# A change to a kernel

A Trainium2 kernel in raw Bass. Each change is traced through the code before it is run; then its result is given, and at the end why.

## The inputs

From the reference program:

~~~python
D_MODEL = 1024
BATCH = 1
SEQ = 2048
DEPTH = 2
CHUNK = 64
D_MIX = D_MODEL
HEAD_DIM = 64
ATT_WIDTH = D_MIX // 2
ATT_HEADS = ATT_WIDTH // HEAD_DIM
ATT_KV_HEADS = ATT_HEADS // 4
ATT_GROUP = ATT_HEADS // ATT_KV_HEADS
KV_WIDTH = ATT_KV_HEADS * HEAD_DIM
WINDOW = 128
WINDOW_CHUNKS = WINDOW // CHUNK
POOL_WIDTH = D_MIX // 4
POOL_WINDOWS = (2, 4, 8, 16)
POOL_GROUPS = len(POOL_WINDOWS)
POOL_GROUP_DIM = POOL_WIDTH // POOL_GROUPS
RET_WIDTH = D_MIX // 4
RET_HEADS = RET_WIDTH // HEAD_DIM
ROPE_BASE = 10000.0
IN_SIZES = (ATT_WIDTH, KV_WIDTH, KV_WIDTH, POOL_WIDTH, RET_WIDTH, RET_WIDTH, RET_WIDTH, RET_WIDTH)
D_IN = sum(IN_SIZES)
IN_SPLITS = [int(s) for s in np.cumsum(IN_SIZES)[:-1]]
N_EXPERTS = 32
N_EXPERT_GROUPS = 8
EXPERTS_PER_GROUP = N_EXPERTS // N_EXPERT_GROUPS
TOP_K = 2
D_EXPERT = D_MODEL // 2
EPS = 1e-6
kernel_name = "hybrid_swa_pool_retention_grouped_moe"
_drawn_inputs = setup_inputs
def setup_inputs(seed: int = 0) -> dict:
    key = jax.random.key(seed)
    ks = jax.random.split(key, 16)
    f32 = jnp.float32
    n = lambda k, shape, sc: jax.random.normal(k, shape, f32) * sc
    return {
        "x": n(ks[0], (BATCH, SEQ, D_MODEL), 1.0),
        "norm_mix": 1.0 + n(ks[1], (DEPTH, D_MODEL), 0.1),
        "w_in": n(ks[2], (DEPTH, D_MODEL, D_IN), D_MODEL ** -0.5),
        "q_norm": 1.0 + n(ks[3], (DEPTH, HEAD_DIM), 0.1),
        "k_norm": 1.0 + n(ks[4], (DEPTH, HEAD_DIM), 0.1),
        "sinks": n(ks[5], (DEPTH, ATT_HEADS), 0.5),
        "pool_w": n(ks[6], (DEPTH, POOL_GROUPS, POOL_GROUP_DIM, POOL_GROUP_DIM), POOL_GROUP_DIM ** -0.5),
        "pool_scale": 1.0 + n(ks[7], (DEPTH, POOL_WIDTH), 0.1),
        "w_out": n(ks[8], (DEPTH, D_MIX, D_MODEL), 0.5 * D_MIX ** -0.5),
        "norm_ffn": 1.0 + n(ks[9], (DEPTH, D_MODEL), 0.1),
        "router_w": n(ks[10], (D_MODEL, N_EXPERTS), D_MODEL ** -0.5),
        "router_b": n(ks[11], (N_EXPERTS,), 0.01),
        "w_gate": n(ks[12], (DEPTH, N_EXPERTS, D_MODEL, D_EXPERT), D_MODEL ** -0.5),
        "w_up": n(ks[13], (DEPTH, N_EXPERTS, D_MODEL, D_EXPERT), D_MODEL ** -0.5),
        "w_down": n(ks[14], (DEPTH, N_EXPERTS, D_EXPERT, D_MODEL), 0.5 * D_EXPERT ** -0.5),
    }
def setup_inputs(seed=0):
    import zlib
    import numpy as np
    out = dict(_drawn_inputs(seed))
    spreads = {}
    factors = {'sinks': 6.636}
    for name, (base, spread) in spreads.items():
        noise = np.random.default_rng([zlib.crc32(name.encode()), seed]).standard_normal(out[name].shape)
        drawn = base * np.exp(spread * noise) if base else spread * noise
        out[name] = __import__('jax').numpy.asarray(drawn.astype(out[name].dtype))
    for name, factor in factors.items():
        out[name] = (out[name] * factor).astype(out[name].dtype)
    return out
~~~

## The kernel

This version passes the check below. Parts that the changes do not touch are left out, as marked.

~~~python
from contextlib import ExitStack
import numpy as np
import concourse.bass as bass
from concourse import mybir
P = 128
SEQ, D, DEPTH = 2048, 1024, 2
TILES = SEQ // P
DC = D // P
DIN = 2048
HD = 64
QW, KVW, UW, RW = 512, 128, 256, 256
Q0, K0, V0 = 0, QW, QW + KVW
# ... lines 13 to 15 left out
NE, DE = 32, 512
FC = DE // P
NT = 168
NT1 = NT - P
WIDTHS = (112, 128, 144, NT)
ROUNDS = -(-SEQ // NT)
STRIDE = ROUNDS * NT
PADS = 256
EPS = 1e-6
BIG = 1e30
ARENA = 25024
WINDOWS = (2, 4, 8, 16)
# ... lines 28 to 33 stand in the diff
CONSTS = {}
_at = 0
for _name, _n in (("ident", P), ("before", P), ("ones", P), ("causal", P), ("pool_cur", 4 * P),
                  ("pool_first", 4 * P), ("pool_prev", 4 * P), ("gamma", 128), ("rev8", 8),
                  ("rev32", 32), ("slot0", 32), ("thr", ROUNDS), ("token", 1)):
# ... lines 39 to 41 left out
def constant_arrays():
    c = np.zeros((P, NCONST), np.float64)
    def put(name, a):
        at, n = CONSTS[name]
        c[:, at:at + n] = np.asarray(a, np.float64).reshape(P, n)
# ... lines 47 to 51 left out
    cur, first, prev = (np.zeros((P, 4, P)) for _ in range(3))
    for n, w in enumerate(WINDOWS):
        band = (j - i >= 0) & (j - i < w)
        cur[:, n] = band / w - (i == j)
# ... lines 56 to 72 left out
    at = (np.arange(SEQ) % P + 1)[:, None]
    scale = np.concatenate([gamma[None] ** at, gamma[None] ** -at * HD ** -0.5], 1)
# ... lines 75 to 79 left out
def small_parameters(norm_mix, norm_ffn, q_norm, k_norm, sinks, pool_w, pool_scale, router_w, router_b):
# ... lines 81 to 85 left out
    router = np.broadcast_to(router_w.reshape(DC, P, NE).transpose(1, 0, 2).reshape(1, P, DC * NE), (DEPTH, P, DC * NE))
    bias = np.broadcast_to(router_b.reshape(1, 1, NE), (DEPTH, P, NE))
# ... lines 88 to 90 left out
def program(nc, x, small, w_in, w_out, w_gate, w_up, w_down, consts_d, rot_d, pads_d, out):
    hrows = nc.dram_tensor("hrows", (SEQ + PADS, D), F32).ap()
    table = nc.dram_tensor("table", (NE * STRIDE, 2), I32).ap()
    with ExitStack() as ctx:
        def sb(name, cols, dt=F32):
            return ctx.enter_context(nc.sbuf_tensor(name, [P, cols], dt))
        def sem(name):
            return ctx.enter_context(nc.semaphore(name))
        bank = [ctx.enter_context(nc.psum_tensor(f"bank{i}", [P, 512], F32)) for i in range(8)]
        bA, bB, bC, bD, bE, bF, bIP0, bIP1 = bank
        bIP = [bIP0, bIP1]
        cst = sb("cst", NCONST)
        def const(name, p0=0, p1=P):
            at, n = CONSTS[name]
            return cst[p0:p1, at:at + n]
        ident, before, ones, causal = (const(n) for n in ("ident", "before", "ones", "causal"))
# ... lines 107 to 116 stand in the diff
        pw = par[:, 26:154].rearrange("p (j e) -> p j e", j=2)
        pscale = par[:, 154:156]
        rw = par[:, 156:412].rearrange("p (d e) -> p d e", d=DC)
        rb = par[:, 412:444]
        qgs = sb("qgs", 1)
        base = sb("base", 32)
        count = sb("count", 4)
        rounds = sb("rounds", 1, I32)
        tab0 = sb("tab0", 64, I32)
        tab1 = sb("tab1", 64, I32)
        counts = sb("counts", 32, I32)
        cur = [sb(f"cur{b}", 4, I32) for b in range(2)]
        rows_in = [sb(f"rows_in{b}", 2, I32) for b in range(2)]
# ... lines 130 to 186 stand in the diff
        proj_psum, proj_ready = sem("proj_psum"), sem("proj_ready")
        qk_ready, rope_ready, pe_qkrT = sem("qk_ready"), sem("rope_ready"), sem("pe_qkrT")
        qkT_ready, rT_ready, pe_scores = sem("qkT_ready"), sem("rT_ready"), sem("pe_scores")
        neg_max, exp_done, probs_ready = sem("neg_max"), sem("exp_done"), sem("probs_ready")
        inner_ready, pe_h2T, h2T_ready, pe_router = sem("inner_ready"), sem("pe_h2T"), sem("h2T_ready"), sem("pe_router")
        pe_ykv, kvd_read, ysq_ready, z_ready = sem("pe_ykv"), sem("kvd_read"), sem("ysq_ready"), sem("z_ready")
        exp_gate, silu_ready, yc_ready = sem("exp_gate"), sem("silu_ready"), sem("yc_ready")
        pe_pT, pT_ready, pe_lin, pool_ready = sem("pe_pT"), sem("pT_ready"), sem("pe_lin"), sem("pool_ready")
        pe_ycT, ycT_ready, pe_pv, attn_ready = sem("pe_ycT"), sem("ycT_ready"), sem("pe_pv"), sem("attn_ready")
        vw_ready = sem("vw_ready")
        pe_oproj, x_new = sem("pe_oproj"), sem("x_new")
        sumsq_2, h2n_ready = sem("sumsq_2"), sem("h2n_ready")
        exp_router, picks_ready, pe_rank = sem("exp_router"), sem("picks_ready"), sem("pe_rank")
        rank_read = sem("rank_read")
        slots_ready = sem("slots_ready")
        passed = sem("passed")
# ... lines 203 to 208 stand in the diff
        x_adds = sem("x_adds")
        targets_ready = sem("targets_ready")
        block = ctx.enter_context(nc.Block())
        def gu_at(f, k, w):
            n = 2 * f + k
            return (bC, bD, bE)[n // 3][:, (n % 3) * NT:(n % 3) * NT + w]
        def wait_alone(e, s, value):
            e.wait_ge(s, value)
            e.sem_inc(passed, 1)
# ... lines 218 to 227 left out
        def has_next(s):
            return not isinstance(s, int) or s < TILES - 1
# ... lines 230 to 235 left out
        def half_count(l, s, b):
            if isinstance(s, int):
# ... lines 238 to 242 left out
        def rows(t):
            return bass.ds(t * P, P)
        @block.sync
        def _(e):
# ... lines 247 to 249 left out
            with e.Fori(0, DEPTH) as l:
                h0 = e.snap(halves)
                def load_x(dst, full, t):
                    with e.If(l == 0):
                        e.dma_start(dst, x[rows(t), :]).then_inc(full, 16)
                    with e.Else():
                        e.dma_start(dst, out[rows(t), :]).then_inc(full, 16)
                def load_par():
                    e.dma_start(par[:, :], small[bass.ds(l, 1)].rearrange("o p n -> p (o n)")).then_inc(par_full, 16)
# ... lines 259 to 265 stand in the diff
                wait_alone(e, down_done, h0 * 2 + 2)
                with e.If(l == 0):
                    wait_alone(e, x_adds, 1)
                    for k in range(PADS // P):
                        e.dma_start(hrows[SEQ + k * P:SEQ + (k + 1) * P, :], h2n).then_inc(pad_rows, 16)
                        e.dma_start(out[SEQ + k * P:SEQ + (k + 1) * P, :], h2n).then_inc(pad_rows, 16)
                with e.Else():
                    load_par()
                    wait_alone(e, x_adds, h0 * 2 + 1)
                    e.dma_start(xf[0], out[rows(0), :]).then_inc(xf_full[0], 16)
                e.dma_start(win[:, 3], w_in[bass.ds(l, 1), :, 1536:2048].rearrange(
                    "o (d p) c -> p (o d) c", p=P)).then_inc(win_full[3], 16)
                def rest():
                    e.dma_start(wout[:, :, :], w_out[bass.ds(l, 1)].rearrange(
                        "o (d p) c -> p (o d) c", p=P)).then_inc(wout_full, 16)
                    e.dma_start(table.rearrange("(p n) k -> p (n k)", p=P),
                                pads_d.rearrange("(p n) k -> p (n k)", p=P)).then_inc(table_clear, 16)
                def step(s, b, front, back, tail):
                    t0 = l * TILES + s
                    if tail:
                        wait_alone(e, h2n_ready, t0 - 1)
# ... lines 287 to 293 stand in the diff
                        e.dma_start(rt[b].rearrange("p n h d -> p (n h d)"), rot_d[rows(s), :]).then_inc(rt_full[b], 16)
                        if back:
                            wait_alone(e, hn_ready, t0)
                        if has_next(s):
                            load_x(xf[1 - b], xf_full[1 - b], s + 1)
                        if tail:
                            wait_alone(e, x_stored, (t0 - 1) * 16)
                        load_x(xr[b], xr_full[b], s)
                    if front and not back:
                        rest()
# ... lines 304 to 321 stand in the diff
                with e.Fori(0, R) as r:
                    h = e.snap(halves)
                    wait_alone(e, x_adds, h * 2 + 1)
                    def expert(i, half, b):
                        n = h * 2 + i
                        slot = i * STRIDE + r * NT
                        wait_alone(e, gu_done, n * 2 + 2)
                        e.dma_start(tab0[:, :].rearrange("p (e k) -> p e k", k=2)[:, bass.ds(i, 1)].rearrange("p o k -> p (o k)"),
                                    table[bass.ds(slot, P), :]).then_inc(tab_full[b], 16)
                        e.dma_start(tab1[0:NT1, :].rearrange("p (e k) -> p e k", k=2)[:, bass.ds(i, 1)].rearrange("p o k -> p (o k)"),
# ... lines 332 to 341 stand in the diff
            e.wait_ge(x_stored, DEPTH * TILES * 16)
            e.wait_ge(h_stored, DEPTH * TILES * 16)
            e.wait_ge(table_clear, DEPTH * 16)
            e.wait_ge(pad_rows, PADS // P * 32)
        @block.gpsimd
        def _(e):
            e.memset(h2n, 0.0)
            for k in range(2):
                e.memset(v0w[k], 0.0)
                e.memset(upv[k], 0.0)
            e.memset(kTr, 0.0)
            e.drain().then_inc(x_adds, 1)
            halves = e.alloc_register("pool_halves")
            e.reg_mov(halves, 0)
            with e.Fori(0, DEPTH) as l:
                wait_alone(e, table_clear, (l + 1) * 16)
                def step(s, b, front, back, tail):
                    t0 = l * TILES + s
                    o = 1 - b
                    if back:
                        wait_alone(e, silu_ready, t0)
                        wait_alone(e, z_ready, t0)
                        e.tensor_tensor(yc.rearrange("p (j a e) -> p a j e", j=2, a=2), z,
                                        sg.rearrange("p (j a e) -> p a j e", j=2, a=2), ALU.mult).then_inc(yc_ready, 1)
                    if tail:
                        wait_alone(e, slots_ready, t0 - 1)
                        for k in range(2):
                            e.indirect_dma_start(
                                table, bass.IndirectOffsetOnAxis(ap=sloti[b][:, k:k + 1].bitcast(U32), axis=0),
                                pay[b][:, 2 * k:2 * k + 2], None).then_inc(slots_written, 16)
                    if front:
                        wait_alone(e, proj_ready, t0 * 4 + 3)
                        wait_alone(e, rt_full[b], half_count(l, s, b))
                        src = proj[b][:, RQ0:RQ0 + 512].rearrange("p (h k d) -> p h k d", h=8, k=2)
                        dst = rk.rearrange("p (h k d) -> p h k d", h=8, k=2)
# ... lines 377 to 387 left out
                        e.tensor_copy(upv[b][96:128, :], proj[b][96:128, U0:U0 + UW]).then_inc(rope_ready, 1)
# ... lines 389 to 393 left out
                        e.tensor_copy(v0w[o][64:128, :], proj[b][64:128, V0:V0 + KVW]).then_inc(vw_ready, 1)
                        e.drain()
                    if tail:
                        wait_alone(e, slots_written, (t0 - 1) * 32)
                        e.nop().then_inc(slots_free, 1)
# ... lines 399 to 403 left out
                with e.Fori(0, R):
# ... lines 405 to 407 left out
                    def gather(i, half, b):
                        wait_alone(e, tab_full[b], (h + half + 1) * 32)
# ... lines 410 to 414 left out
                        e.indirect_dma_start(xg[0:NT1, 1, :], None, hrows, bass.IndirectOffsetOnAxis(
                            ap=rows_in[b][0:NT1, 1:2].bitcast(U32), axis=0)).then_inc(gathered, 16)
# ... lines 417 to 419 left out
                    def add(n, b, following=None):
                        wait_alone(e, y_read, n * 4 + 1)
# ... lines 422 to 430 left out
                        e.drain().then_inc(x_adds, 1)
# ... lines 432 to 448 left out
        def _(e):
# ... lines 450 to 454 left out
            with e.Fori(0, DEPTH) as l:
                e.wait_ge(par_full, (l + 1) * 16)
                def sumsq_front(s, b):
                    e.wait_ge(xf_full[b], half_count(l, s, b))
                    a(squares, xf[b], ACT.Square, accum_out=stat[:, 0:1]).then_inc(sumsq_f, 1)
                sumsq_front(0, 0)
                def step(s, b, front, back, tail):
                    t0 = l * TILES + s
                    o = 1 - b
                    if back:
# ... lines 465 to 468 left out
                        a(kTr[:, :, o, :], bD[:, 0:256].rearrange("p (g n) -> p g n", g=2), ACT.Copy,
                          scale=kg).then_inc(qkT_ready, 1)
                        e.wait_ge(proj_ready, t0 * 4)
                        a(eg, proj[o][:, RG0:RG0 + RW], ACT.Exp, scale=-1.0).then_inc(exp_gate, 1)
                    if front:
# ... lines 474 to 477 left out
                        a(proj[b][:, 0:512], bIP0[:, :], ACT.Copy).then_inc(proj_ready, 1)
                    if back:
                        e.wait_ge(neg_max, t0)
                        for k in range(2):
                            for g in range(4):
                                n = 4 * k + g
                                a(pr[:, k, g], (bC, bD)[k][:, g * P:(g + 1) * P], ACT.Exp, bias=stat[:, 16 + n:17 + n],
                                  scale=1.0, accum_out=stat[:, 24 + n:25 + n])
                        a(stat[:, 40:48], stat[:, 32:40], ACT.Exp).then_inc(exp_done, 1)
                    if front:
                        e.wait_ge(proj_psum, t0 * 4 + 2)
                        a(proj[b][:, 512:1024], bIP1[:, :], ACT.Copy).then_inc(proj_ready, 1)
                    if tail:
                        e.wait_ge(pe_router, t0 - 1)
                        a(es, bA[:, 0:32], ACT.Exp, scale=-1.0).then_inc(exp_router, 1)
# ... lines 493 to 497 left out
                    if front:
                        e.wait_ge(proj_psum, t0 * 4 + 3)
                        a(proj[b][:, 1024:1536], bIP0[:, :], ACT.Copy).then_inc(proj_ready, 1)
                    if back:
                        e.wait_ge(pe_pT, t0)
                        for k in range(2):
                            a(prT[:, k].rearrange("p g n -> p (g n)"), (bC, bD)[k][:, :], ACT.Copy)
                        e.drain().then_inc(pT_ready, 1)
                        e.wait_ge(pe_lin, t0)
                        for j in range(2):
                            a(mixT[:, 4 + j], bB[:, j * P:(j + 1) * P], ACT.Copy, scale=pscale[:, j:j + 1])
                        e.drain().then_inc(pool_ready, 1)
                    if front:
                        e.wait_ge(proj_psum, t0 * 4 + 4)
                        a(proj[b][:, 1536:2048], bIP1[:, :], ACT.Copy).then_inc(proj_ready, 1)
                    if back:
                        e.wait_ge(pe_pv, t0)
                        a(mixT[:, 0:4].rearrange("p j n -> p (j n)"), bF[:, :], ACT.Copy).then_inc(attn_ready, 1)
                        e.wait_ge(x_new, t0 * 2)
                        a(squares, xr[o], ACT.Square, accum_out=stat[:, 4:5]).then_inc(sumsq_2, 1)
                steps(e, step)
# ... lines 519 to 549 stand in the diff
        def _(e):
            v = nc.vector
            e.nop().then_inc(rank_read, 1)
            e.nop().then_inc(slots_free, 2)
# ... lines 554 to 559 stand in the diff
                w = dst.shape[1]
                val, y, t = newton[:, 0:w], newton[:, 16:16 + w], newton[:, 32:32 + w]
                v.tensor_scalar(val, src, 1.0 / n, EPS, ALU.mult, ALU.add)
                e.drain()
                v.tensor_scalar(t.bitcast(I32), val.bitcast(I32), 1, None, ALU.logical_shift_right)
                e.drain()
                v.tensor_scalar(y.bitcast(I32), t.bitcast(I32), -1.0, float(0x5f3759df), ALU.mult, ALU.add)
                e.drain()
                for k in range(3):
                    v.tensor_tensor(t, y, y, ALU.mult)
                    e.drain()
                    v.scalar_tensor_tensor(out=t, in0=t, scalar=-0.5, in1=val, op0=ALU.mult, op1=ALU.mult)
                    e.drain()
                    v.scalar_tensor_tensor(out=dst if k == 2 else y, in0=t, scalar=1.5, in1=y, op0=ALU.add, op1=ALU.mult)
                    e.drain()
            def bc(ap, shape):
                return ap.to_broadcast(shape)
            def norm_front(l, s):
                e.wait_ge(sumsq_f, l * TILES + s + 1)
                rstd(stat[:, 1:2], stat[:, 0:1], D)
            e.wait_ge(consts_full, 16)
            with e.Fori(0, DEPTH) as l:
# ... lines 582 to 586 left out
                def hn_of(s, b):
                    norm_front(l, s)
                    v.tensor_scalar(hn, xf[b], stat[:, 1:2], None, ALU.mult).then_inc(hn_ready, 1)
# ... lines 590 to 595 left out
                e.wait_ge(x_adds, e.snap(halves) * 2 + 1)
                hn_of(0, 0)
                def step(s, b, front, back, tail):
# ... lines 599 to 602 left out
                    if back:
                        e.wait_ge(pe_qkrT, t0)
                        v.tensor_copy(rT.rearrange("p j n -> p (j n)"), bE[:, :]).then_inc(rT_ready, 1)
# ... lines 606 to 631 left out
                    if back:
# ... lines 633 to 637 left out
                        v.tensor_tensor(sg, eg, proj[o][:, RG0:RG0 + RW], ALU.mult).then_inc(silu_ready, 1)
# ... lines 639 to 643 left out
                        v.tensor_tensor(pr.rearrange("p a g n -> p (a g) n"), pr.rearrange("p a g n -> p (a g) n"),
                                        bc(stat[:, 24:32].unsqueeze(2), [P, 8, P]), ALU.mult).then_inc(probs_ready, 1)
# ... lines 646 to 660 left out
                    if back:
                        e.wait_ge(pe_ycT, t0)
                        v.tensor_copy(mixT[:, 6:8].rearrange("p j n -> p (j n)"), bE[:, 0:256]).then_inc(ycT_ready, 1)
# ... lines 664 to 683 left out
                    if back:
                        for k in range(2):
# ... lines 686 to 689 left out
                            v.tensor_tensor(xr[o][:, cols], xr[o][:, cols], bIP[k][:, :], ALU.add).then_inc(x_new, 1)
# ... lines 691 to 698 left out
                        v.tensor_scalar(h2n, xr[o], stat[:, 5:6], None, ALU.mult).then_inc(h2n_ready, 1)
# ... lines 700 to 708 left out
                def route(l, s, b):
# ... lines 710 to 738 left out
                    v.tensor_tensor(pick, oh1, oh2, ALU.add).then_inc(picks_ready, 1)
# ... lines 740 to 747 left out
                def place(l, s, b):
# ... lines 749 to 759 left out
                    v.tensor_tensor_reduce(junk, oh1, slots, 1.0, 0.0, ALU.mult, ALU.add, slotf[:, 0:1])
                    e.drain()
                    v.tensor_tensor_reduce(junk, oh2, slots, 1.0, 0.0, ALU.mult, ALU.add, slotf[:, 1:2])
                    e.drain().then_inc(rank_read, 1)
                    v.tensor_copy(sloti[b][:, :], slotf).then_inc(slots_ready, 1)
                v.tensor_copy(tok[:, :], bc(const("token"), [P, 2]))
                e.drain()
                steps(e, step)
                v.tensor_tensor(base[:, :], base[:, :], const("slot0"), ALU.subtract)
# ... lines 769 to 772 left out
                v.tensor_scalar(junk[:, 0:ROUNDS], const("thr"), count[:, 0:1], None, ALU.is_lt)
                e.drain()
                v.tensor_reduce(count[:, 1:2], junk[:, 0:ROUNDS], X, ALU.add)
                e.drain()
                v.tensor_copy(rounds[:, :], count[:, 1:2]).then_inc(rounds_ready, 1)
                R = read_rounds(e, l)
                with e.Fori(0, R):
                    h = e.snap(halves)
# ... lines 781 to 800 stand in the diff
        def _(e):
            halves = e.alloc_register("pe_halves")
            e.reg_mov(halves, 0)
            mm = nc.tensor.matmul
            def tr(dst, src, m=P):
                return nc.tensor.transpose(dst, src, ident[0:m, 0:m])
            e.wait_ge(consts_full, 16)
            with e.Fori(0, DEPTH) as l:
                e.wait_ge(y_read, e.snap(halves) * 8 + 1)
                e.wait_ge(par_full, (l + 1) * 16)
                def step(s, b, front, back, tail):
                    t0 = l * TILES + s
                    o = 1 - b
                    first = isinstance(s, int) and s == 1
                    def chunk(n, part=(0, DC)):
# ... lines 816 to 853 left out
                    if back:
                        e.wait_ge(qkT_ready, t0)
                        for g in range(2):
                            for c in range(2):
                                for a in range(2):
                                    ph = slice(64 * a, 64 * a + 64)
                                    q = qT[ph, g, c].rearrange("p j n -> p (j n)")
                                    at = (2 * g + c) * P
                                    dst = (bC, bD)[a]
# ... lines 863 to 886 left out
                    if back:
# ... lines 888 to 893 left out
                        for g in range(4):
                            ph = slice(64 * (g % 2), 64 * (g % 2) + 64)
                            dst = bB[ph, 256 + P * (g // 2):256 + P * (g // 2) + P]
# ... lines 897 to 905 left out
                        for a in range(2):
                            for j in range(2):
                                ph = slice(64 * a, 64 * a + 64)
                                dst = (bE, bF)[a][:, 64 * j:64 * j + 64]
# ... lines 910 to 930 left out
                    if back:
                        e.wait_ge(pT_ready, t0)
                        e.wait_ge(vw_ready, t0)
                        for a in range(2):
                            ph = slice(64 * a, 64 * a + 64)
                            for g in range(2):
                                for c in range(2):
                                    val = (v0w[o] if c == 0 else proj[o][:, V0:V0 + KVW])[:, 64 * g:64 * g + 64]
                                    dst = bF[ph, :].rearrange("p (j n) -> p j n", j=4)[:, 2 * g:2 * g + 2, 64 * c:64 * c + 64]
                                    i = mm(dst, val, prT[:, a, 2 * g + c], start=True, stop=True)
                        i.then_inc(pe_pv, 1)
                    if tail:
                        e.wait_ge(picks_ready, t0 - 1)
                        mm(bA[:, 32:64], before, pick, start=True, stop=True)
                        mm(bA[:, 64:96], ones, pick, start=True, stop=True).then_inc(pe_rank, 1)
# ... lines 946 to 970 left out
                with e.Fori(0, R) as r:
                    h = e.snap(halves)
                    seen = e.snap(r * NT)
                    def x_in(n, first, ks=range(4)):
                        if ks[0] == 0:
                            e.wait_ge(gathered, (n + 1) * 32)
                        for k in ks:
                            if k < 2 and not first:
                                e.wait_ge(y_read, (n - 1) * 4 + k)
                            if k >= 2:
                                e.wait_ge(xT_read, n * 4 + k - 1)
                            for j in range(2):
                                d = 2 * k + j
                                at = (bA, bB)[k % 2][:, j * NT:j * NT + NT]
                                tr(at[:, 0:P], xg[:, 0, d * P:(d + 1) * P])
                                i = tr(at[:, P:NT], xg[0:NT1, 1, d * P:(d + 1) * P], NT1)
                            i.then_inc(pe_xT, 1)
                    def y_out(n, ks=range(4)):
                        if ks[0] == 0:
                            e.wait_ge(yT_ready, n)
                        for k in ks:
                            if k >= 2:
                                wait_alone(e, y_read, (n - 1) * 4 + k)
                            m0, m = (0, P) if k < 2 else (P, NT1)
                            for j in range(4):
# ... lines 996 to 1032 stand in the diff
                    def expert(i, half, b):
# ... lines 1034 to 1049 stand in the diff
                    experts(e, expert)
                    y_out(h * 2 + NE)
                    e.reg_add(halves, halves, NE // 2)
_SMALL = ["norm_mix", "norm_ffn", "q_norm", "k_norm", "sinks", "pool_w", "pool_scale", "router_w", "router_b"]
def kernel(**inputs):
# ... lines 1055 to 1058 left out
    arrays = {"x": inputs["x"].reshape(SEQ, D), "small": small_parameters(*(inputs[n] for n in _SMALL))}
    arrays.update((name, inputs[name]) for name in ("w_in", "w_out", "w_gate", "w_up", "w_down"))
# ... lines 1061 to 1064 left out
    out = nc.dram_tensor("out", (SEQ + PADS, D), F32, kind="ExternalOutput").ap()
    program(nc, *args, out)
    r = run_bass_kernel_spmd(nc, [arrays], core_ids=[0]).results[0]["out"]
    return r[:SEQ].reshape(1, SEQ, D)
~~~

## The check

Each version is built for the chip and then run in the instruction-level simulator with its race detector on. The run must end, and the outputs must be finite and agree with the reference within bounds. A version can fail by a data race, a semaphore race, a deadlock, NaN or inf, wrong values, a read of memory that it has not written, or a refusal by the build. The simulator fills memory that was never written with NaN and refuses most reads of bytes that still belong to an earlier tile. The race detector takes semaphore waits and drains, with what follows from them, as order. Queue order serves between TensorE's matmuls and transposes, except in the row-tile case below; on another engine it does not order a compute instruction's write after an earlier compute instruction's read, whatever the distance. It also counts as data races, when nothing orders them, two engines on one PSUM bank and 32-partition quadrant, reads included; two matmuls from different row tiles of one tiling mode into one bank and quadrant; and two Pool instructions in which different Q7 cores both read or both write the same 16 partitions, the cores being counted from each operand's start partition. A wait on an engine's compute instruction covers its earlier compute instructions. Most reads of SBUF or PSUM bytes last written under another tensor's name are refused, padding included.

## Change 1, to the kernel above

~~~diff
--- before.py
+++ after.py
@@ -28,6 +28,7 @@
 F32 = mybir.dt.float32
 I32 = mybir.dt.int32
 U32 = mybir.dt.uint32
+F32R = mybir.dt.float32r
 ALU = mybir.AluOpType
 ACT = mybir.ActivationFunctionType
 X = mybir.AxisListType.X
@@ -107,10 +108,6 @@
         pool_cur = const("pool_cur").rearrange("p (g n) -> p g n", g=4)
         pool_first = const("pool_first").rearrange("p (g n) -> p g n", g=4)
         pool_prev = const("pool_prev").rearrange("p (g n) -> p g n", g=4)
-        wts = sb("wts", 24576)
-        win = wts[:, 0:16384].rearrange("p (n d c) -> p n d c", n=4, d=DC)
-        wout = wts[:, 16384:24576].rearrange("p (d c) -> p d c", d=DC)
-        wexp = wts[:, :].rearrange("p (b g n) -> p b g n", b=2, g=3)
         par = sb("par", 2 * DC + 2 + 8 + 128 + 2 + 256 + 32)
         gmix, gffn = par[:, 0:8], par[:, 8:16]
         qg, kg, sink = par[:, 16:17], par[:, 17:18], par[:, 18:26]
@@ -130,57 +127,67 @@
         stat = sb("stat", 64)
         newton = sb("newton", 48)
         tok = sb("tok", 2)
-        arena = sb("arena", ARENA)
-        used = {"mix": 0, "moe": 0}
-        def part(phase, n):
-            at = used[phase]
-            used[phase] = at + n
-            assert used[phase] <= ARENA, used
-            return arena[:, at:at + n]
-        xf = [part("mix", D) for _ in range(2)]
-        xr = [part("mix", D) for _ in range(2)]
-        hn, hT = part("mix", D), part("mix", D).rearrange("p (d n) -> p d n", d=DC)
-        proj = [part("mix", DIN) for _ in range(2)]
-        h2n, h2T = part("mix", D), part("mix", D).rearrange("p (d n) -> p d n", d=DC)
-        sq, qn, kn = part("mix", 640), part("mix", 512), part("mix", 256)
-        rk = part("mix", 512)
-        rtmp = part("mix", 1024).rearrange("p (n h d) -> p n h d", n=4, h=8)
-        rt = [part("mix", 512).rearrange("p (n h d) -> p n h d", n=2, h=8) for _ in range(2)]
-        qT = part("mix", 512).rearrange("p (g c j n) -> p g c j n", g=2, c=2, j=2)
-        kTr = part("mix", 512).rearrange("p (g r n) -> p g r n", g=2, r=2)
-        rT = part("mix", 512).rearrange("p (j n) -> p j n", j=4)
-        pr = part("mix", 1024).rearrange("p (a g n) -> p a g n", a=2, g=4)
-        prT = part("mix", 1024).rearrange("p (a g n) -> p a g n", a=2, g=4)
-        v0w = [part("mix", 128) for _ in range(2)]
-        upv = [part("mix", 256) for _ in range(2)]
-        iT = part("mix", 512).rearrange("p (h n) -> p h n", h=4)
-        dT = part("mix", 256).rearrange("p (j n) -> p j n", j=2)
-        state = [part("mix", 128).rearrange("p (j e) -> p j e", j=2) for _ in range(2)]
-        kv = part("mix", 128).rearrange("p (j e) -> p j e", j=2)
-        ysq, z = (part("mix", 256).rearrange("p (a j e) -> p a j e", a=2, j=2) for _ in range(2))
-        yc = part("mix", 256)
-        squares = part("mix", 512).bitcast(mybir.dt.bfloat16)
-        eg, sg = part("mix", 256), part("mix", 256)
-        mixT = part("mix", D).rearrange("p (d n) -> p d n", d=DC)
-        es, sc, bi, mb, mb2 = (part("mix", 32) for _ in range(5))
-        r32, oh1, oh2, pick, slots, junk = (part("mix", 32) for _ in range(6))
-        g2, g2n = part("mix", 16).rearrange("p (g k) -> p g k", g=8), part("mix", 16).rearrange("p (g k) -> p g k", g=8)
-        g8 = [part("mix", 8) for _ in range(6)]
-        slotf = part("mix", 2)
         sloti = [sb(f"sloti{b}", 2, I32) for b in range(2)]
         pay = [sb(f"pay{b}", 4, I32) for b in range(2)]
-        xg = part("moe", 2 * D).rearrange("p (k d) -> p k d", k=2)
-        xT = part("moe", DC * NT).rearrange("p (d n) -> p d n", d=DC)
-        sgm = part("moe", FC * NT).rearrange("p (f n) -> p f n", f=FC)
-        hTm = part("moe", FC * NT).rearrange("p (f n) -> p f n", f=FC)
-        yTs = part("moe", DC * NT).rearrange("p (d n) -> p d n", d=DC)
-        ysb = part("moe", 2 * D).rearrange("p (k d) -> p k d", k=2)
+        mix_memory = ExitStack()
+        wts = mix_memory.enter_context(nc.sbuf_tensor("wts", [P, 24576], F32))
+        win = wts[:, 0:16384].rearrange("p (n d c) -> p n d c", n=4, d=DC)
+        wout = wts[:, 16384:24576].rearrange("p (d c) -> p d c", d=DC)
+        arena = mix_memory.enter_context(nc.sbuf_tensor("arena", [P, ARENA], F32))
+        used = [0]
+        def part(n):
+            at = used[0]
+            used[0] = at + n
+            assert used[0] <= ARENA, used
+            return arena[:, at:at + n]
+        xf = [part(D) for _ in range(2)]
+        xr = [part(D) for _ in range(2)]
+        h2n = part(D)
+        hn, hT = part(D), part(D).rearrange("p (d n) -> p d n", d=DC)
+        proj = [part(DIN) for _ in range(2)]
+        h2T = part(D).rearrange("p (d n) -> p d n", d=DC)
+        sq, qn, kn = part(640), part(512), part(256)
+        rk = part(512)
+        rtmp = part(1024).rearrange("p (n h d) -> p n h d", n=4, h=8)
+        rt = [part(512).rearrange("p (n h d) -> p n h d", n=2, h=8) for _ in range(2)]
+        qT = part(512).rearrange("p (g c j n) -> p g c j n", g=2, c=2, j=2)
+        kTr = part(512).rearrange("p (g r n) -> p g r n", g=2, r=2)
+        rT = part(512).rearrange("p (j n) -> p j n", j=4)
+        pr = part(1024).rearrange("p (a g n) -> p a g n", a=2, g=4)
+        prT = part(1024).rearrange("p (a g n) -> p a g n", a=2, g=4)
+        v0w = [part(128) for _ in range(2)]
+        upv = [part(256) for _ in range(2)]
+        iT = part(512).rearrange("p (h n) -> p h n", h=4)
+        dT = part(256).rearrange("p (j n) -> p j n", j=2)
+        state = [part(128).rearrange("p (j e) -> p j e", j=2) for _ in range(2)]
+        kv = part(128).rearrange("p (j e) -> p j e", j=2)
+        ysq, z = (part(256).rearrange("p (a j e) -> p a j e", a=2, j=2) for _ in range(2))
+        yc = part(256)
+        squares = part(512).bitcast(mybir.dt.bfloat16)
+        eg, sg = part(256), part(256)
+        mixT = part(D).rearrange("p (d n) -> p d n", d=DC)
+        es, sc, bi, mb, mb2 = (part(32) for _ in range(5))
+        r32, oh1, oh2, pick, slots, junk = (part(32) for _ in range(6))
+        g2, g2n = part(16).rearrange("p (g k) -> p g k", g=8), part(16).rearrange("p (g k) -> p g k", g=8)
+        g8 = [part(8) for _ in range(6)]
+        slotf = part(2)
+        mix_memory.close()
+        w_raw = sb("w_raw", 12 * 1024).rearrange("p (u n) -> p u n", u=12)
+        w_hi = sb("w_hi", 12 * 1024, F32R).rearrange("p (u n) -> p u n", u=12)
+        xg = sb("xg", 2 * D).rearrange("p (k d) -> p k d", k=2)
+        ysb = sb("ysb", 2 * D).rearrange("p (k d) -> p k d", k=2)
+        yTs = sb("yTs", DC * NT).rearrange("p (d n) -> p d n", d=DC)
+        sgm = sb("sgm", FC * NT).rearrange("p (f n) -> p f n", f=FC)
+        hid = sb("hid", FC * NT).rearrange("p (f n) -> p f n", f=FC)
+        x_hi, x_lo = (sb(f"x_{n}", DC * NT, F32R).rearrange("p (d n) -> p d n", d=DC) for n in ("hi", "lo"))
+        hid_hi, hid_lo = (sb(f"hid_{n}", FC * NT, F32R).rearrange("p (f n) -> p f n", f=FC) for n in ("hi", "lo"))
+        w_lo = sb("w_lo", 12 * 1024, F32R).rearrange("p (u n) -> p u n", u=12)
         consts_full, pad_rows = sem("consts_full"), sem("pad_rows")
         par_full, wout_full = sem("par_full"), sem("wout_full")
         win_full = [sem(f"win_full{n}") for n in range(4)]
         xf_full, xr_full, rt_full = ([sem(f"{n}_full{b}") for b in range(2)] for n in ("xf", "xr", "rt"))
         x_stored, h_stored, table_clear = sem("x_stored"), sem("h_stored"), sem("table_clear")
-        w_full = [[sem(f"w_full{g}{b}") for b in range(2)] for g in range(3)]
+        w_full = [sem(f"w_full{g}") for g in range(3)]
         tab_full = [sem(f"tab_full{b}") for b in range(2)]
         slots_written, gathered, added = sem("slots_written"), sem("gathered"), sem("added")
         sumsq_f, hn_ready, pe_hnT, hT_ready = sem("sumsq_f"), sem("hn_ready"), sem("pe_hnT"), sem("hT_ready")
@@ -203,6 +210,8 @@
         slots_free = sem("slots_free")
         rounds_ready = sem("rounds_ready")
         gu_done, down_done = sem("gu_done"), sem("down_done")
+        hi_ready, lo_ready = sem("hi_ready"), sem("lo_ready")
+        first_half = sem("first_half")
         pe_xT, xT_read = sem("pe_xT"), sem("xT_read")
         pe_y, y_read = sem("pe_y"), sem("y_read")
         silu_done, hid_ready, yT_ready = sem("silu_done"), sem("hid_ready"), sem("yT_ready")
@@ -259,7 +268,7 @@
                 with e.If(l == 0):
                     e.dma_start(xf[0], x[rows(0), :]).then_inc(xf_full[0], 16)
                     load_par()
-                wait_alone(e, down_done, h0 * 2 + 1)
+                wait_alone(e, lo_ready, h0 * 24 + 9)
                 for n in range(3):
                     e.dma_start(win[:, n], w_in[bass.ds(l, 1), :, n * 512:(n + 1) * 512].rearrange(
                         "o (d p) c -> p (o d) c", p=P)).then_inc(win_full[n], 16)
@@ -287,7 +296,7 @@
                         e.dma_start(hrows[rows(s - 2), :], h2n).then_inc(h_stored, 16)
                     if isinstance(s, int) and s == TILES:
                         wait_alone(e, proj_psum, (l + 1) * TILES * 4)
-                        load_weights(0, 0)
+                        load_weights(0)
                     if front:
                         if tail:
                             wait_alone(e, rope_ready, t0 - 1)
@@ -304,18 +313,19 @@
                     if back:
                         wait_alone(e, x_new, t0 * 2)
                         e.dma_start(out[rows(s - 1), :], xr[1 - b]).then_inc(x_stored, 16)
-                def load_weights(i, b, n=None):
-                    for g in range(2):
-                        for k, w in enumerate((w_gate, w_up)):
-                            src = w[bass.ds(l, 1), bass.ds(i, 1), g * 512:(g + 1) * 512, :]
-                            e.dma_start(wexp[:, b, g, k * 2048:(k + 1) * 2048].rearrange("p (d f) -> p d f", d=4),
-                                        src.rearrange("o u (d p) f -> p (o u d) f", p=P)).then_inc(w_full[g][b], 16)
-                    if n is not None:
-                        wait_alone(e, down_done, n + 1)
-                    for k in range(2):
-                        src = w_down[bass.ds(l, 1), bass.ds(i, 1), k * 256:(k + 1) * 256, :]
-                        e.dma_start(wexp[:, b, 2, k * 2048:(k + 1) * 2048].rearrange("p (f c) -> p f c", f=2),
-                                    src.rearrange("o u (f p) c -> p (o u f) c", p=P)).then_inc(w_full[2][b], 16)
+                def load_weights(i, n=None):
+                    for g in range(3):
+                        if n is not None:
+                            wait_alone(e, lo_ready, n * 12 + 4 * g + 1)
+                        for k in range(2):
+                            if g < 2:
+                                src = (w_gate, w_up)[k][bass.ds(l, 1), bass.ds(i, 1), g * 512:(g + 1) * 512, :]
+                                dst = w_raw[:, 4 * g:4 * g + 4, 512 * k:512 * k + 512]
+                                e.dma_start(dst, src.rearrange("o u (d p) f -> p (o u d) f", p=P)).then_inc(w_full[g], 16)
+                            else:
+                                src = w_down[bass.ds(l, 1), bass.ds(i, 1), k * 256:(k + 1) * 256, :]
+                                e.dma_start(w_raw[:, 8 + 2 * k:10 + 2 * k],
+                                            src.rearrange("o u (f p) c -> p (o u f) c", p=P)).then_inc(w_full[g], 16)
                 steps(e, step)
                 R = read_rounds(e, l)
                 wait_alone(e, slots_written, (l + 1) * TILES * 32)
@@ -332,10 +342,9 @@
                                     table[bass.ds(slot + P, NT1), :]).then_inc(tab_full[b], 16)
                         if isinstance(i, int) and i == 0:
                             with e.If(r > 0):
-                                wait_alone(e, down_done, n + 1)
-                                load_weights(i, b)
+                                load_weights(i, n)
                         else:
-                            load_weights(i, b, n)
+                            load_weights(i, n)
                     experts(e, expert)
                     e.reg_add(halves, halves, NE // 2)
             wait_alone(e, x_adds, e.snap(halves) * 2 + 1)
@@ -519,31 +528,51 @@
                 R = read_rounds(e, l)
                 with e.Fori(0, R):
                     h = e.snap(halves)
-                    def y_out(n, b):
-                        e.wait_ge(x_adds, n)
-                        for k in range(4):
-                            e.wait_ge(pe_y, (n - 1) * 4 + k + 1)
-                            m = P if k < 2 else NT1
-                            a(ysb[0:m, k // 2, (k % 2) * 512:(k % 2) * 512 + 512], (bA, bB)[k % 2][0:m, :],
-                              ACT.Copy, scale=cur[b][0:m, 1 + 2 * (k // 2):2 + 2 * (k // 2)].bitcast(F32)).then_inc(y_read, 1)
+                    def y_out(n, b, k):
+                        if k == 0:
+                            e.wait_ge(x_adds, n)
+                        e.wait_ge(pe_y, (n - 1) * 4 + k + 1)
+                        m = P if k < 2 else NT1
+                        a(ysb[0:m, k // 2, (k % 2) * 512:(k % 2) * 512 + 512], (bA, bB)[k % 2][0:m, :],
+                          ACT.Copy, scale=cur[b][0:m, 1 + 2 * (k // 2):2 + 2 * (k // 2)].bitcast(F32)).then_inc(y_read, 1)
+                    def high(n, u0, u1):
+                        if u0 % 4 == 0:
+                            e.wait_ge(w_full[u0 // 4], (n + 1) * 32)
+                        for u in range(u0, u1):
+                            a(w_hi[:, u], w_raw[:, u], ACT.Copy).then_inc(hi_ready, 1)
+                    high(h * 2, 0, 8)
                     def expert(i, half, b):
                         n = h * 2 + i
-                        if isinstance(i, int) and i == 0:
+                        first, last = (isinstance(i, int) and i == k for k in (0, NE - 1))
+                        if first:
                             e.wait_ge(targets_ready, e.snap(turns) + 1)
+                            high(n, 8, 12)
                         else:
-                            y_out(n, 1 - b)
+                            high(n, 8, 10)
+                            y_out(n, 1 - b, 0)
+                            y_out(n, 1 - b, 1)
+                            high(n, 10, 11)
+                            y_out(n, 1 - b, 2)
+                            high(n, 11, 12)
+                            y_out(n, 1 - b, 3)
+                        if not last:
+                            e.wait_ge(first_half, n + 1)
+                            high(n + 1, 0, 4)
                         e.wait_ge(gu_done, n * 2 + 5)
                         a(sgm[:, 0:2], bC[:, 0:3 * NT].rearrange("p (k n) -> p k n", n=NT)[:, 0::2], ACT.Silu).then_inc(silu_done, 1)
                         a(sgm[:, 2], gu_at(2, 0, NT), ACT.Silu).then_inc(silu_done, 1)
                         e.wait_ge(gu_done, n * 2 + 6)
                         a(sgm[:, 3], gu_at(3, 0, NT), ACT.Silu).then_inc(silu_done, 1)
+                        if not last:
+                            high(n + 1, 4, 8)
                         e.wait_ge(down_done, n + 3)
                         for k, bk in enumerate((bF, bIP0, bIP1)):
                             m = 3 if k < 2 else 2
                             a(yTs[:, 3 * k:3 * k + m].rearrange("p d n -> p (d n)"), bk[:, 0:m * NT], ACT.Copy)
                         e.drain().then_inc(yT_ready, 1)
                     experts(e, expert)
-                    y_out(h * 2 + NE, 1)
+                    for k in range(4):
+                        y_out(h * 2 + NE, 1, k)
                     e.reg_add(halves, halves, NE // 2)
                     e.reg_add(turns, turns, 1)
         @block.vector
@@ -554,6 +583,7 @@
             e.nop().then_inc(gu_done, 4)
             e.nop().then_inc(down_done, 2)
             e.nop().then_inc(y_read, 1)
+            e.nop().then_inc(lo_ready, 9)
             halves = e.alloc_register("dve_halves")
             e.reg_mov(halves, 0)
             def rstd(dst, src, n):
@@ -781,20 +811,41 @@
                     def x_in(n):
                         for k in range(4):
                             e.wait_ge(pe_xT, n * 4 + k + 1)
-                            v.tensor_tensor(xT[:, 2 * k:2 * k + 2], (bA, bB)[k % 2][:, 0:2 * NT].rearrange("p (d n) -> p d n", d=2),
-                                            bc(gffn[:, 2 * k:2 * k + 2].unsqueeze(2), [P, 2, NT]), ALU.mult).then_inc(xT_read, 1)
+                            bk = (bA, bB)[k % 2]
+                            v.tensor_tensor(x_hi[:, 2 * k:2 * k + 2], bk[:, 0:2 * NT].rearrange("p (d n) -> p d n", d=2),
+                                            bc(gffn[:, 2 * k:2 * k + 2].unsqueeze(2), [P, 2, NT]), ALU.mult)
+                            e.drain()
+                            for j in range(2):
+                                d = 2 * k + j
+                                v.scalar_tensor_tensor(out=x_lo[:, d], in0=bk[:, j * NT:j * NT + NT], scalar=gffn[:, d:d + 1],
+                                                       in1=x_hi[:, d], op0=ALU.mult, op1=ALU.subtract)
+                            e.drain().then_inc(xT_read, 1)
+                    def low(n, u0, u1):
+                        for u in range(u0, u1):
+                            e.wait_ge(hi_ready, n * 12 + u + 1)
+                            v.tensor_tensor(w_lo[:, u], w_raw[:, u], w_hi[:, u], ALU.subtract).then_inc(lo_ready, 1)
+                    def hidden(f0, f1, up):
+                        v.tensor_tensor(hid[:, f0:f1], sgm[:, f0:f1], up, ALU.mult)
+                        v.tensor_tensor(hid_hi[:, f0:f1], sgm[:, f0:f1], up, ALU.mult)
+                        e.drain()
+                        v.tensor_tensor(hid_lo[:, f0:f1], hid[:, f0:f1], hid_hi[:, f0:f1], ALU.subtract).then_inc(hid_ready, 1)
                     x_in(h * 2)
+                    low(h * 2, 0, 8)
                     def expert(i, half, b):
                         n = h * 2 + i
+                        last = isinstance(i, int) and i == NE - 1
+                        low(n, 8, 12)
+                        if not last:
+                            low(n + 1, 0, 4)
                         e.wait_ge(silu_done, n * 3 + 1)
-                        v.tensor_tensor(hTm[:, 0], sgm[:, 0], gu_at(0, 1, NT), ALU.mult).then_inc(hid_ready, 1)
+                        hidden(0, 1, gu_at(0, 1, NT).unsqueeze(1))
                         e.wait_ge(silu_done, n * 3 + 2)
-                        v.tensor_tensor(hTm[:, 1:3], sgm[:, 1:3], bD[:, 0:3 * NT].rearrange("p (k n) -> p k n", n=NT)[:, 0::2],
-                                        ALU.mult).then_inc(hid_ready, 1)
+                        hidden(1, 3, bD[:, 0:3 * NT].rearrange("p (k n) -> p k n", n=NT)[:, 0::2])
                         e.wait_ge(silu_done, n * 3 + 3)
-                        v.tensor_tensor(hTm[:, 3], sgm[:, 3], gu_at(3, 1, NT), ALU.mult).then_inc(hid_ready, 1)
-                        if not (isinstance(i, int) and i == NE - 1):
+                        hidden(3, 4, gu_at(3, 1, NT).unsqueeze(1))
+                        if not last:
                             x_in(n + 1)
+                            low(n + 1, 4, 8)
                     experts(e, expert)
                     e.reg_add(halves, halves, NE // 2)
         @block.tensor
@@ -996,37 +1047,43 @@
                                 d = 4 * (k % 2) + j
                                 i = tr((bA, bB)[k % 2][0:m, j * P:(j + 1) * P], yTs[:, d, m0:m0 + m])
                             i.then_inc(pe_y, 1)
-                    def hidden(b, f, k, d, w):
-                        lhs = wexp[:, b, d // 4, k * 2048 + d % 4 * 512 + f * P:k * 2048 + d % 4 * 512 + f * P + P]
+                    def mm3(dst, lhs, rhs_hi, rhs_lo, start, stop):
+                        mm(dst, w_hi[lhs], rhs_hi, start=start, stop=False, skip_group_check=True)
+                        mm(dst, w_hi[lhs], rhs_lo, start=False, stop=False, skip_group_check=True)
+                        return mm(dst, w_lo[lhs], rhs_hi, start=False, stop=stop, skip_group_check=True)
+                    def hidden(f, k, d, w):
+                        lhs = (slice(None), d, slice(k * 512 + f * P, k * 512 + f * P + P))
                         start = d == 0 and k == 0 and f != 1
-                        return mm(gu_at(f, k, w), lhs, xT[:, d, 0:w], start=start, stop=(d == DC - 1), skip_group_check=True)
+                        return mm3(gu_at(f, k, w), lhs, x_hi[:, d, 0:w], x_lo[:, d, 0:w], start, d == DC - 1)
                     e.wait_ge(y_read, h * 8 + 1)
                     x_in(h * 2, True)
-                    def products(i, n, half, b, w):
+                    def products(i, n, w):
                         first, last = (isinstance(i, int) and i == k for k in (0, NE - 1))
                         for d in range(4):
                             for k in range(2):
                                 for f in range(FC):
-                                    hidden(b, f, k, d, w)
+                                    j = hidden(f, k, d, w)
+                            if d == 3:
+                                j.then_inc(first_half, 1)
                             if not first and d >= 1:
                                 y_out(n, ((0, 1), (2,), (3,))[d - 1])
-                        wait_alone(e, w_full[1][b], (h + half + 1) * 32)
+                        wait_alone(e, lo_ready, n * 12 + 17)
                         for f in range(FC):
                             for k in range(2):
                                 for d in range(4, DC):
-                                    j = hidden(b, f, k, d, w)
+                                    j = hidden(f, k, d, w)
                             if f >= 2:
                                 j.then_inc(gu_done, 1)
                         if not last:
                             x_in(n + 1, isinstance(i, int), (0, 1))
-                        wait_alone(e, w_full[2][b], (h + half + 1) * 32)
+                        wait_alone(e, lo_ready, n * 12 + 21)
                         for f in range(FC):
                             if f != 2:
                                 wait_alone(e, hid_ready, n * 3 + (1, 2, 2, 3)[f])
                             for d in range(DC):
-                                lhs = wexp[:, b, 2, f * D + d * P:f * D + d * P + P]
+                                lhs = (slice(None), 8 + f, slice(d * P, d * P + P))
                                 dst = (bF, bIP0, bIP1)[d // 3][:, (d % 3) * NT:(d % 3) * NT + w]
-                                j = mm(dst, lhs, hTm[:, f, 0:w], start=(f == 0 and d % 3 == 0), stop=(f == FC - 1), skip_group_check=True)
+                                j = mm3(dst, lhs, hid_hi[:, f, 0:w], hid_lo[:, f, 0:w], f == 0 and d % 3 == 0, f == FC - 1)
                             if f < 2 and not last:
                                 x_in(n + 1, False, (f + 2,))
                         j.then_inc(down_done, 1)
@@ -1034,16 +1091,16 @@
                         n = h * 2 + i
                         def at_width(k):
                             if k == len(WIDTHS) - 1:
-                                products(i, n, half, b, NT)
+                                products(i, n, NT)
                                 return
                             with e.If(tokens <= seen + WIDTHS[k]):
-                                products(i, n, half, b, WIDTHS[k])
+                                products(i, n, WIDTHS[k])
                             with e.Else():
                                 at_width(k + 1)
                         e.wait_ge(xT_read, n * 4 + 4)
-                        wait_alone(e, w_full[0][b], (h + half + 1) * 32)
+                        wait_alone(e, lo_ready, n * 12 + 13)
                         if isinstance(i, int) and i == 0:
-                            products(i, n, half, b, NT)
+                            products(i, n, NT)
                         else:
                             tokens = e.value_load(counts[0:1, bass.ds(i, 1)], min_val=0, max_val=SEQ)
                             at_width(0)
~~~

### Trace

Step 1, the hunks in order.
- `F32R` is named.
- The one `wts` block with its `wexp` view goes.
- `arena` and `wts` are entered on `mix_memory`, which is closed after the mix views are cut. The expert buffers then become tensors of their own: `w_raw`, `w_hi`, `xg`, `ysb`, `yTs`, `sgm`, `hid`, `x_hi`, `x_lo`, `hid_hi`, `hid_lo`, `w_lo`. `h2n` moves up in the arena.
- `w_full` becomes three semaphores; `hi_ready`, `lo_ready` and `first_half` are new.
- Sync: `win` waits on `lo_ready`; `load_weights` has one buffer with a wait per group.
- ACT: `high` rounds weights and `y_out` is split by k.
- DVE: `lo_ready` starts at 9; `x_in` makes two parts; `low` and `hidden` are new.
- PE: `mm3` makes three products on banks bC to bF, bIP0 and bIP1; its waits move to `lo_ready`.

Step 2, the layout in fp32 columns from the start of the closed block. `wts` is 24576 and `w_raw` plus `w_hi` are 12288 + 12288 = 24576, so those two fill `wts` exactly. Within the arena the expert tensors follow:
- `xg` 0 to 2048, `ysb` to 4096, `yTs` (8 × 168 = 1344) to 5440
- `sgm` (672) to 6112, `hid` to 6784
- `x_hi` to 8128, `x_lo` to 9472
- `hid_hi` to 10144, `hid_lo` to 10816
- `w_lo` (12288) to 23104

The expert set is 47680 columns against 49600 freed, so space does not grow beyond what the mix phase takes.

Step 3, the mix parts in the same columns:
- `xf` to 2048, `xr` to 4096, `h2n` to 5120, `hn` to 6144, `hT` to 7168
- `proj` to 11264, `h2T` to 12288, `sq`/`qn`/`kn` (1408) to 13696
- `rk` to 14208, `rtmp` to 15232, `rt` to 16256, `qT` to 16768
- `kTr` 16768 to 17280, `rT` to 17792, `pr` to 18816, `prT` to 19840
- `v0w` 19840 to 20096, `upv` 20096 to 20608

So `w_lo` (10816 to 23104) lies over `kTr`, `v0w` and `upv`. In the earlier layout the moe parts ended at 2048 + 1344 + 672 + 672 + 1344 + 2048 = 8128, short of all three. What in the mix phase has to live through the expert phase is therefore now a real question; it is taken up in step 9.

Step 4, are the `lo_ready` counts right? DVE starts it at 9 and adds 12 per expert. `load_weights(i, n)` waits for `n * 12 + 4 * g + 1`, which is 9 + (n − 1) · 12 + 4g + 4: group g of expert n − 1 has been split. For n = 1, g = 0 the value is 13 = 9 + 4. PE waits for 13, 17 and 21 plus 12n, which are 4, 8 and 12 units of expert n. The layer-start wait `h0 * 24 + 9` covers all experts, since one half is two experts. The counts agree.

Step 5, may `w_hi` or `w_lo` be overwritten while PE reads? Units 0 to 3 of n + 1 follow `first_half >= n + 1`, put on the last product of d = 3. Units 4 to 7 follow `gu_done >= n * 2 + 6`, with 4 given at the start and 2 per expert. Units 8 to 11 follow ACT's earlier `down_done` wait, n + 3 with 2 at the start. `low` waits on `hi_ready`, so `w_lo` inherits each order. ACT's rewrite of `w_hi` also follows DVE's read of it, through PE's `lo_ready` wait.

Step 6, is there a cycle of waits at a middle expert? ACT does `high(n, 8, 10)`, then `y_out` k = 0 and 1. PE makes `pe_y` for these after d = 1, k = 2 after d = 2, k = 3 after d = 3. PE's k = 2 needs `y_read` from ACT's k = 0, which needs `pe_y` already made, `x_adds >= n` from Pool and weights whose load waits on units split earlier. `first_half` is raised before PE's last `y_out`. DVE's `low(n + 1, 0, 4)` stands before `silu_done`, but its `hi_ready` comes from ACT before ACT's `gu_done` wait. Sync's load for n + 1 waits on `gu_done` of n − 1 and on units of n that DVE has taken by then. The chain advances, and the last expert skips the n + 1 parts by `if not last`.

Step 7, layer 0 entry. `w_raw` is loaded after `proj_psum` reaches the layer's end, so `win[:, 0:3]` is no longer read. `w_hi` covers `win[:, 3]` and `wout`; ACT writes it after its `steps`, whose last back part waits on `x_new`, made from the output projection. The pads read `h2n` under `arena`, after the memset's `x_adds`, and only at l == 0. Whether the last `x_stored` is waited on before `ysb` covers `xr` rests on left-out lines.

Step 8, operand legality. `w_hi`, `x_hi` and `hid_hi` are written as float32r by ACT or DVE and both matmul operands are float32r. The PSUM reads are by DVE and ACT, one PSUM tensor each: `hidden` pairs `sgm` in SBUF with one bank. The Trainium skill's PSUM page says a matmul without `first_mm` accumulates where the bit is set; `mm3` passes `start` only to its first product, so its other two add. Nothing fails here.

Step 9, back to step 3: which of the overlaid parts are read in layer 1 before being rewritten? The Pool program sets them once:

`e.memset(v0w[k], 0.0)`, `e.memset(upv[k], 0.0)`, `e.memset(kTr, 0.0)`

All stand before `with e.Fori(0, DEPTH) as l:`. In layer 0 the expert phase runs `v.tensor_tensor(w_lo[:, u], w_raw[:, u], w_hi[:, u], ALU.subtract)` for u = 0 to 11, all 128 partitions. `v0w` lies at offset 19840 − 10816 = 9024 in `w_lo`, so unit 8 writes over it. After that these bytes belong to `w_lo`.

Layer 1, tile 0: its back part is step s = 1, o = 0. PE reads `v0w[o]` as `val`, all 128 partitions, for c = 0. The printed writer of the upper half is `e.tensor_copy(v0w[o][64:128, :], proj[b][64:128, ...])`; at s = 0, b = 0 it writes `v0w[1]`. Rows 64 to 127 of `v0w[0]` thus rest on what stood there before the layer, formerly tile 15's copy in layer 0, now `w_lo`. Could step s = 1's own copy, which does write `v0w[0]`, come first? PE waits only for `vw_ready >= t0`, the copies through s = 0, so that copy is for tile 2.

`kTr` has the same shape of fault: ACT writes only `kTr[:, :, o, :]`, and the other slot relied on the memset or the last layer. `upv` gets only rows 96 to 127 per tile. Their PE reads are partly left out, so they add weight only.

Step 10, does an unseen line renew the zeros? The memsets that set them are printed above the layer loop, and the diff adds none inside it. The left-out Pool lines had no need to renew these bytes before the change.

Step 11, weighing. Layer 0 traces through with orders and counts that agree. In layer 1 at tile 0, PE reads bytes of `v0w[0]` (and probably `kTr` and `upv`) last written as `w_lo`. This does not depend on the schedule, and the check refuses such a read by name before any value is compared. The forecast is a refused read of another tensor's bytes in the second layer.

Verdict before the run: it reads memory that it has not written, or goes out of bounds (chance of passing: 6 in 100).

### Result

The version failed with a data race.

~~~text
RaceCondition: Single-core race (core 0)
READ(w_raw) without proper synchronization with prior op WRITE(w_raw) that updates w_full1 to 16, but this READ only waited on w_full1 >= 0. The prior op is SDMA packets on HWDGE queue of SP (qSPDynamicHW) engines 0,1,2,3,4,5,6,7,8,9,10,11,12,13,14,15 (#92 on engine 0).
Prior Instruction I-402 :  SP DMACopy out=[dt.float32@w_raw_set+4096:[[12288, 128], [1024, 4], [1, 512]], R64[SP_bcreg0_lo:SP_bcreg0_hi]] in=[dt.float32@in_w_gate_set:R[SP_tmp_400][[512, 128], [65536, 4], [1, 512]], R64[SP_bcreg0_lo:SP_bcreg0_hi]] queue=qSPDynamicHW mode=Copy oob_is_err=True cce_op=AluOpType.bypass single_packet=False ant_dge_precooked=True  update:S[w_full1]+=16
Current Instruction I-1691 : ACT Activation out=[dt.float32r@w_hi_set+4096:[[12288, 128], [1, 1024]]] in=[dt.float32@w_raw_set+4096:[[12288, 128], [1, 1024]], 0, 1, 0] func=ActivationFunctionType.Copy  update:S[hi_ready]++1
~~~

## Trying a fix

In the message, SP's write I-402 fills `w_raw` units 4 to 7 (offset 4096) and raises `w_full1` to 16; ACT's I-1691 copies unit 4 into `w_hi` having waited on `w_full1 >= 0`. The change's `high(h * 2, 0, 8)` tests only `u0 % 4 == 0`, so it waits on `w_full[0]` and crosses into group 1 without a wait. Two loads of 16 need 32. The test belongs inside the loop, covering every group crossed; other calls keep their waits, and DVE's `low` follows `hi_ready`. The change also put `w_lo` over `v0w`, `upv` and `kTr`, as step 9 found: their memsets stand before the layer loop. They move into it, where Pool's last `y_read` wait has likely ordered PE's reads of `w_lo`.

~~~diff
--- before.py
+++ after.py
@@ -356,12 +356,13 @@
         def _(e):
             e.memset(h2n, 0.0)
-            for k in range(2):
-                e.memset(v0w[k], 0.0)
-                e.memset(upv[k], 0.0)
-            e.memset(kTr, 0.0)
             e.drain().then_inc(x_adds, 1)
             halves = e.alloc_register("pool_halves")
             e.reg_mov(halves, 0)
             with e.Fori(0, DEPTH) as l:
+                for k in range(2):
+                    e.memset(v0w[k], 0.0)
+                    e.memset(upv[k], 0.0)
+                e.memset(kTr, 0.0)
+                e.drain()
                 wait_alone(e, table_clear, (l + 1) * 16)
                 def step(s, b, front, back, tail):
@@ -537,7 +538,7 @@
                           ACT.Copy, scale=cur[b][0:m, 1 + 2 * (k // 2):2 + 2 * (k // 2)].bitcast(F32)).then_inc(y_read, 1)
                     def high(n, u0, u1):
-                        if u0 % 4 == 0:
-                            e.wait_ge(w_full[u0 // 4], (n + 1) * 32)
                         for u in range(u0, u1):
+                            if u % 4 == 0:
+                                e.wait_ge(w_full[u // 4], (n + 1) * 32)
                             a(w_hi[:, u], w_raw[:, u], ACT.Copy).then_inc(hi_ready, 1)
                     high(h * 2, 0, 8)
~~~

Each group of `w_raw` is now awaited at 32 per expert before its first copy, which closes the reported race. The memsets renew the carried bytes under `arena` in each layer, and the drain orders Pool's own copies after them. ACT's `kTr` write must follow them through `rope_ready` and `pe_qkrT`, which rests on left-out PE lines. Other layer-entry overlaps, such as `x_stored` against `ysb`, may still show, so passing is likely but not sure. Chance of passing: 66 in 100.

The patched version passed the check.

The pass confirms the missing wait on `w_full[1]`: with the test inside the loop no race is reported; the patched version was not run on a chip. That wait cures the fault and keeps the rest of the change. The need for the memsets is unproven; their order rests on guessed left-out lines. It repeats the memsets and a drain each layer. I-402 does not fill units 4 to 7: `[1, 512]` is half of each unit.

## Why change 1 failed

Loads are counted by groups of four units, so a wait for one group's semaphore does not cover a copy of a unit in a later group. A test made once per call, on `u0`, holds only for a range that stays in one group. The later calls of `high` either begin a group and stay in it, or, as `(10, 11)` and `(11, 12)`, follow one that did.

Before the change PE itself waited on `w_full[1][b]` before using that group. The change moved PE to `lo_ready`, which ACT's unguarded copies feed.

A chip is exposed too: the Trainium skill's DMA page says that only the full increment means that the data has landed, and that completion is not FIFO per issuing engine. ACT could round stale bytes; how often was not measured.

The trace in hindsight. No step checked which load each `high` call waits for. Step 1 noted "`w_full` becomes three semaphores", step 4 recounted only `lo_ready`, and step 5 asked only whether `w_hi` or `w_lo` is overwritten too early. Whether `w_raw` had arrived was assumed. Step 11's "Layer 0 traces through with orders and counts that agree" is therefore false. The forecast of a refused read in the second layer falls with it: the race is met at layer 0's first expert phase, before the overlay of step 9 can matter.

Step 9's fault was not reached in the failing run. The printed code supports it for `v0w`, with unit 8 of `w_lo` over `v0w[0]`. The patched version renews `v0w`, `upv` and `kTr` in each layer and passes, so it does not show the refusal itself.

To carry over. When a load is split over several semaphores and a helper takes a range of units, put every call's range through the wait condition and check that each group it touches is waited for, the longest opening call included.
